# A change to a kernel

A Trainium2 kernel in Tile. Each change is traced through the code before it is run; then its result is given, and at the end why.

## The inputs

From the reference program:

~~~python
D_MODEL = 2048
BATCH = 1
SEQ = 256
DEPTH = 1
MIX_WIDTH = D_MODEL
ATTN_WIDTH = MIX_WIDTH // 2
SSM_WIDTH = MIX_WIDTH - ATTN_WIDTH
HEAD_DIM = 64
N_Q_HEADS = ATTN_WIDTH // HEAD_DIM
KV_RATIO = 8
N_KV_HEADS = N_Q_HEADS // KV_RATIO
KV_DIM = N_KV_HEADS * HEAD_DIM
WINDOW = 128
SSM_GROUP = 16
N_SSM_GROUPS = SSM_WIDTH // SSM_GROUP
STATE = 64
IN_COLS = ATTN_WIDTH + 2 * KV_DIM + SSM_WIDTH
D_FF = ((8 * D_MODEL // 3 + 255) // 256) * 256
CONV_WIDTH = 3
EPS = 1e-6
NEG = -1e30
kernel_name = "hybrid_swa_s5_convffn_sandwich_adaln"
_drawn_inputs = setup_inputs
def setup_inputs(seed: int = 0) -> dict:
    key = jax.random.key(seed)
    ks = jax.random.split(key, 32)
    nrm = jax.random.normal
    G, P, H = N_SSM_GROUPS, STATE, SSM_GROUP
    return {
        "x": nrm(ks[0], (BATCH, SEQ, D_MODEL), jnp.float32),
        "c": nrm(ks[1], (BATCH, D_MODEL), jnp.float32),
        "w_ada": nrm(ks[2], (DEPTH, D_MODEL, 6 * D_MODEL), jnp.float32) * (0.5 * D_MODEL ** -0.5),
        "b_ada": nrm(ks[3], (DEPTH, 6 * D_MODEL), jnp.float32) * 0.02,
        "g_pre_mix": 1.0 + 0.1 * nrm(ks[4], (DEPTH, D_MODEL), jnp.float32),
        "g_post_mix": 1.0 + 0.1 * nrm(ks[5], (DEPTH, D_MODEL), jnp.float32),
        "w_in": nrm(ks[6], (DEPTH, D_MODEL, IN_COLS), jnp.float32) * D_MODEL ** -0.5,
        "attn_sinks": nrm(ks[7], (DEPTH, N_Q_HEADS), jnp.float32),
        "lam_re": -0.5 + 0.01 * nrm(ks[8], (DEPTH, G, P), jnp.float32),
        "lam_im": jnp.pi * jnp.arange(P, dtype=jnp.float32)[None, None, :]
                  + 0.01 * nrm(ks[9], (DEPTH, G, P), jnp.float32),
        "log_step": jax.random.uniform(ks[10], (DEPTH, G), jnp.float32,
                                       minval=math.log(1e-3), maxval=math.log(1e-1)),
        "ssm_b_re": nrm(ks[11], (DEPTH, G, P, H), jnp.float32) * (2 * H) ** -0.5,
        "ssm_b_im": nrm(ks[12], (DEPTH, G, P, H), jnp.float32) * (2 * H) ** -0.5,
        "ssm_c_re": nrm(ks[13], (DEPTH, G, H, P), jnp.float32) * 0.5,
        "ssm_c_im": nrm(ks[14], (DEPTH, G, H, P), jnp.float32) * 0.5,
        "ssm_d": nrm(ks[15], (DEPTH, G, H), jnp.float32),
        "w_glu": nrm(ks[16], (DEPTH, SSM_WIDTH, SSM_WIDTH), jnp.float32) * SSM_WIDTH ** -0.5,
        "g_attn_out": 1.0 + 0.1 * nrm(ks[17], (DEPTH, ATTN_WIDTH), jnp.float32),
        "g_ssm_out": 1.0 + 0.1 * nrm(ks[18], (DEPTH, SSM_WIDTH), jnp.float32),
        "w_out": nrm(ks[19], (DEPTH, MIX_WIDTH, D_MODEL), jnp.float32) * MIX_WIDTH ** -0.5,
        "g_pre_ffn": 1.0 + 0.1 * nrm(ks[20], (DEPTH, D_MODEL), jnp.float32),
        "g_post_ffn": 1.0 + 0.1 * nrm(ks[21], (DEPTH, D_MODEL), jnp.float32),
        "w_up": nrm(ks[22], (DEPTH, D_MODEL, 2 * D_FF), jnp.float32) * D_MODEL ** -0.5,
        "conv_w": nrm(ks[23], (DEPTH, CONV_WIDTH, 2 * D_FF), jnp.float32) * CONV_WIDTH ** -0.5,
        "conv_b": nrm(ks[24], (DEPTH, 2 * D_FF), jnp.float32) * 0.01,
        "w_down": nrm(ks[25], (DEPTH, D_FF, D_MODEL), jnp.float32) * D_FF ** -0.5,
    }
def setup_inputs(seed=0):
    import zlib
    import numpy as np
    out = dict(_drawn_inputs(seed))
    spreads = {}
    factors = {'attn_sinks': 3.227, 'lam_re': 8.0, 'conv_b': 7.389}
    for name, (base, spread) in spreads.items():
        noise = np.random.default_rng([zlib.crc32(name.encode()), seed]).standard_normal(out[name].shape)
        drawn = base * np.exp(spread * noise) if base else spread * noise
        out[name] = __import__('jax').numpy.asarray(drawn.astype(out[name].dtype))
    for name, factor in factors.items():
        out[name] = (out[name] * factor).astype(out[name].dtype)
    return out
~~~

## The kernel

This version passes the check below. Parts that the changes do not touch are left out, as marked.

~~~python
import math
from contextlib import ExitStack
import concourse.bass as bass
import concourse.tile as tile
from concourse import mybir
from concourse._compat import with_exitstack
F32 = mybir.dt.float32
F32R = mybir.dt.float32r
AF = mybir.ActivationFunctionType
ALU = mybir.AluOpType
AX = mybir.AxisListType
PSUM = bass.MemoryType.PSUM
DRAM = bass.MemoryType.DRAM
P = 128
D = 2048
KD = D // P
S = 256
FF = 5632
KF = FF // P
HD = 64
T = 8
NC = S // T
NQ = 32
SH = 16
EPS = 1e-6
NEG = -1e30
LATE = 11
DV = (2, 3)
MAGIC = 12582912.0
TWO_PI = 2.0 * math.pi
TP1 = 6.28125
TP2 = 0.0019350051879882812
TP3 = TWO_PI - TP1 - TP2
SH_M, SC_M, GT_M, SH_F, SC_F, GT_F = range(6)
W_AT = (2, 3, 4, 5, 6, 7, 8, 9)
Z_AT = (10, 11, 12, 13, 14, 15)
ON_PE = {(v, m) for v, n in ((SH_M, KD), (GT_M, 10), (SH_F, KD)) for m in range(n)} | {(SC_M, m) for m in (0, 1, 10, 11)}
C1 = {}
_off = 0
for _n, _w in (("cT", 16), ("ident", 128), ("bT", 96), ("g_pre_mix", 16), ("g_pre_ffn", 16), ("g_post_mix", 16), ("g_post_ffn", 16),
               ("g_attn", 8), ("g_ssm", 8), ("sinks", 16), ("lam_re", 32), ("lam_im", 32), ("log_step", 32)):
    C1[_n] = (_off, _w)
    _off += _w
C1W = _off
C1A = C1["lam_re"][0]
def dap(ap, offset, dims):
    return bass.AP(tensor=ap.tensor, offset=ap.offset + offset, ap=[list(d) for d in dims])
@with_exitstack
def decoder_layer(ctx: ExitStack, tc: tile.TileContext, i, out):
    nc = tc.nc
    ctx.enter_context(tc.manual_schedule(engines={mybir.EngineType.SP}))
    V, A, G, PE = nc.vector, nc.scalar, nc.gpsimd, nc.tensor
    class in_order:
        def __init__(self, e):
            self.e, self.last = e, None
        def __getattr__(self, name):
            def call(*args, **kw):
                self.last = self.no_earlier(getattr(self.e, name)(*args, **kw))
                return self.last
            return call
        def no_earlier(self, ins):
            if self.last is not None:
                tc.add_manual_dep(ins.ins, self.last.ins.name, mybir.DependencyInfo(
                    mybir.DependencyClass.NoSync, mybir.DependencyReason.DATA), reason="order")
            return ins
    const = ctx.enter_context(tc.tile_pool(name="const", bufs=1, reuse_waits="tile"))
    rawp = ctx.enter_context(tc.tile_pool(name="rawp", bufs=6, reuse_waits="tile"))
    keep = ctx.enter_context(tc.tile_pool(name="keep", bufs=1, reuse_waits="tile"))
    dram = ctx.enter_context(tc.tile_pool(name="dram", bufs=1, space=DRAM))
    psum = ctx.enter_context(tc.tile_pool(name="psum", bufs=1, space=PSUM))
    def bank(b, name):
        return psum.tile([P, 512], F32, tag=f"b{b}", name=name)
    cnt = [0]
    def raw(src, cols, name, q=None):
        cnt[0] += 1
        t = rawp.tile([P, 2048], F32, tag="raw", name=f"{name}_{cnt[0]}")
        (q or nc.sync).dma_start(t[:, :cols], src)
        return t
    c1 = const.tile([P, C1A], F32, name="c1")
    nc.sync.dma_start(c1, i["consts"][:, :C1A])
    def col(name):
        o_, w_ = C1[name]
        return c1[:, o_:o_ + w_]
    ident = col("ident")
    def ld_x(name, tt):
        t = keep.tile([P, D], F32, tag=f"x{tt}", name=f"{name}{tt}")
        nc.sync.dma_start(t, i["x"][:, tt])
        return t
    x0 = [ld_x("x0", tt) for tt in range(2)]
    stat = const.tile([P, 64], F32, name="stat")
    neg_half = const.tile([P, 2], F32, name="neg_half")
    V.memset(neg_half, -0.5)
    ones = const.tile([P, 32], F32, name="ones")
    V.memset(ones, 1.0)
    sel = const.tile([P, 1], F32, name="sel")
    V.reduce_sum(sel, ident[:, ::32], axis=AX.X)
    csil = const.tile([P, KD], F32, name="csil")
    A.activation(csil, col("cT"), AF.Exp, scale=-1.0)
    V.tensor_scalar_add(csil, csil, 1.0)
    V.reciprocal(csil, csil)
    V.tensor_mul(csil, csil, col("cT"))
    s0 = ExitStack()
    s0.enter_context(tc.manual_schedule(engines={mybir.EngineType.Pool}))
    after = []
    ada = const.tile([P, 6 * KD], F32, name="ada")
    def ada_granule(vec, m, cbc):
        return ada_sum(vec, m, raw(i["w_ada"][vec, m], 2048, f"ada{vec}"), cbc)
    def ada_sum(vec, m, t, cbc):
        dst = ada[:, vec * KD + m:vec * KD + m + 1]
        return nc.vector.tensor_tensor_reduce(t, t, cbc, 1.0, 0.0, ALU.mult, ALU.add, accum_out=dst)
    bp1 = const.tile([P, 6 * KD], F32, name="bp1")
    V.tensor_scalar_add(bp1, col("bT"), 1.0)
    shift = const.tile([P, 2, KD], F32, name="shift")
    scale = const.tile([P, 2, KD], F32, name="scale")
    def ada_mm(ts, ps):
        for v, t in enumerate(ts):
            for kc in range(KD):
                j = kc % 4
                PE.matmul(ps[32 * j:32 * j + 32, v * P:(v + 1) * P], lhsT=csil[:, kc:kc + 1].to_broadcast([P, 32]),
                          rhs=t[:, kc * P:(kc + 1) * P], start=(kc < 4), stop=(kc >= KD - 4), tile_position=(0, 32 * j),
                          skip_group_check=True)
    def ada_cols(part, n, dst):
        for v in range(n):
            PE.matmul(dst[:, v:v + 1], lhsT=part[:, v * P:(v + 1) * P], rhs=sel, start=True, stop=True, skip_group_check=True)
    def rstd_of(dst, sums, width, n):
        V.tensor_scalar(dst, sums, 1.0 / n, EPS, ALU.mult, ALU.add)
        G.tensor_tensor(dst, dst, neg_half[:, :width], ALU.pow)
    def act_scale(dst, src, s_):
        A.activation(dst, src, AF.Copy, scale=s_)
    act = ctx.enter_context(tc.tile_pool(name="act", bufs=1, reuse_waits="tile"))
    s1 = ExitStack()
    s1p = ExitStack()
    p1 = s1.enter_context(tc.tile_pool(name="p1", bufs=1, reuse_waits="tile"))
    p2b = s1.enter_context(tc.tile_pool(name="p2b", bufs=1, reuse_waits="tile"))
    p2 = s1p.enter_context(tc.tile_pool(name="p2", bufs=1, reuse_waits="tile", side="right"))
    hT = [act.tile([P, 8, S], F32, tag=f"A{j}", name=f"hT{j}") for j in range(2)]
    cdiag = p1.tile([P, D], F32, tag="WM", name="cdiag")
# ... lines 138 to 144 left out
    xsq = p1.tile([P, 2, D], F32, tag="Z0", name="xsq")
    czd = p2.tile([P, 2048], F32, tag="X", name="czd")
# ... lines 147 to 149 left out
    t1 = p1.tile([P, 4096], F32, tag="Z1", name="t1")
    t1o = [0]
    def tmp1(*dims):
        n = math.prod(dims)
        t = t1[:, t1o[0]:t1o[0] + n]
        t1o[0] += n
        if len(dims) > 1:
            names = "abcd"[:len(dims)]
            t = t.rearrange(f"p ({' '.join(names)}) -> p {' '.join(names)}", **dict(zip(names, dims)))
        return t
# ... lines 160 to 172 left out
    def norm_rows(dst, r, ps):
        for tt in range(2):
            diag = xsq[:, 0, tt * P:(tt + 1) * P]
            V.tensor_scalar_mul(diag, ident, r[:, tt:tt + 1])
            PE.matmul(ps[:, tt * P:(tt + 1) * P], lhsT=ones[:, :1].to_broadcast([P, P]), rhs=diag, start=True, stop=True)
        A.copy(dst, ps[:, :S])
    norm_rows(rbc, stat[:, 2:4], bank(6, "ps_rn"))
    kdz = keep.tile([P, D], F32, tag="x0", name="kdz")
    cbc = [keep.tile([P, D], F32, tag="x1", name="cbc")]
    KZ = (T - 1) * SH * T
    md = dram.tile([T, SH, 8, P * T], F32, name="md")
    scA, shA, winA = {}, {}, {}
    def ld_ada(k):
        scA[k] = raw(i["w_ada"][SC_M, k], 2048, "scm")
        shA[k] = raw(i["w_ada"][SH_M, k], 2048, "shm")
    def ld_win(k):
        winA[k] = raw(i["w_in_a"][k], 1792, "win")
# ... lines 190 to 200 left out
    pwt = const.tile([P, 3, NQ, T + 1], F32, tag="pw", name="pwt")
    pw = [pwt[:, r] for r in range(3)]
    bb = p1.tile([P, 2, NQ, SH], F32, tag="bb", name="bb")
    QN = 4
    def cmul(dst, p_re, p_im, m_re, m_im, op, tmp, e=V):
        e.tensor_mul(dst, p_re, m_re)
        e.tensor_mul(tmp, p_im, m_im)
        e.tensor_tensor(dst, dst, tmp, op)
    def bp(t):
        return t.unsqueeze(3).to_broadcast([P, QN, T, SH])
    def bm(t):
        return t.unsqueeze(2).to_broadcast([P, QN, T, SH])
    W = p1.tile([P, NQ, 2, P], F32, tag="WM", name="W")
    tmp = tmp1(QN, T, SH)
    wts = {}
    def w_chunk(qc, e=G):
        qs = slice(qc * QN, (qc + 1) * QN)
        wt = wts[qc] = act.tile([P, 2, QN, T, SH], F32, tag=f"B{qc % 2}", name=f"wt{qc}")
        rr_, ri_ = pw[0][:, qs, 1:], pw[1][:, qs, 1:]
        br_, bi_ = bb[:, 0, qs], bb[:, 1, qs]
        cmul(wt[:, 0], bp(rr_), bp(ri_), bm(br_), bm(bi_), ALU.subtract, tmp, e)
        cmul(wt[:, 1], bp(rr_), bp(ri_), bm(bi_), bm(br_), ALU.add, tmp, e)
    def w_turn(qc, q2):
        wt = wts[qc]
        ps = bank(7, "ps_wt")
        for qq in range(2):
            for r in range(2):
                PE.transpose(ps[:, (qq * 2 + r) * P:(qq * 2 + r + 1) * P],
                             wt[:, r, q2 * 2 + qq].rearrange("p a b -> p (a b)"), ident)
        q = qc * QN + q2 * 2
        A.copy(W[:, q:q + 2].rearrange("p a b c -> p (a b c)"), ps)
    bd = p2b.tile([P, 2, NQ, 2 * SH], F32, tag="V", name="bd")
    G.memset(bd, 0.0)
    dd = p2.tile([P, 2, 3 * P], F32, tag="s", name="dd", bufs=2)[:, 0, :P].rearrange("p (a b) -> p a b", a=T)
    G.dma_start(dd, i["d_diag"])
    mask = p2.tile([P, 2 * P], F32, name="mask")
    G.dma_start(mask, i["mask"])
    c_in = czd[:, 0:1024].rearrange("p (a b c) -> p a b c", a=2, b=NQ)
    ld_win(1)
    nc.sync.dma_start(c_in, i["ssm_c"])
    Z = []
    def z_chunk(qc, e, ztmp):
        if qc == 0:
            Z.extend(p1.tile([P, NQ, T, SH], F32, tag=f"Z{r}", name=f"Z{r}") for r in range(2))
        qs = slice(qc * QN, (qc + 1) * QN)
        pr, pi, pn = (pw[r][:, qs, :T] for r in range(3))
        cr_, ci_ = c_in[:, 0, qs], c_in[:, 1, qs]
        cmul(Z[0][:, qs], bp(pr), bp(pi), bm(cr_), bm(ci_), ALU.subtract, ztmp, e)
        cmul(Z[1][:, qs], bp(pn), bp(pr), bm(cr_), bm(ci_), ALU.subtract, ztmp, e)
    Z_AT_G = (10, 11)
    accA = [bank(b, f"accA{b}") for b in range(7)]
    wb = {}
    def ld_winb(k4):
        wb[k4] = raw(i["w_in_b"][k4], 2048, "winb")
    def proj_a(k, cts):
        hk = hT[k // 8][:, k % 8]
        for ct in cts:
            PE.matmul(accA[ct // 2][:, (ct % 2) * S:(ct % 2 + 1) * S], lhsT=winA[k][:, ct * P:(ct + 1) * P], rhs=hk,
                      start=(k == 0 and ct % 2 == 0), stop=(k == KD - 1), skip_group_check=True)
    late_ada = [(v, m) for v in (GT_M, SC_F) for m in range(KD) if (v, m) not in ON_PE]
    late_pairs = [(GT_M, m) for m in range(KD) if (GT_M, m) in ON_PE]
    ada_in, pair_in = [], []
    def ld(n=1):
        for vec, m in late_ada[:n]:
            ada_in.append((vec, m, raw(i["w_ada"][vec, m], 2048, f"ada{vec}")))
        del late_ada[:n]
    def ldp():
        vec, m = late_pairs.pop(0)
        pair_in.append((vec, m, raw(i["w_ada"][vec, m], 2048, f"ada{vec}")))
    scn = keep.tile([P, D], F32, tag="cbc", name="scn")
    a8 = [scn[:, r * 512:(r + 1) * 512].rearrange("p (q r i) -> p q r i", q=NQ, r=2) for r in range(2)]
    adap = {}
    loads = "d d w d d w d w w d p p d p p d p p d p p d p p d g d g d g d g d".split()
    def pump(n=1):
        for what in loads[:n]:
            {"w": lambda: ld_winb(len(wb)), "p": ldp, "d": ld, "g": ld_glu}[what]()
        del loads[:n]
    wg_ = []
    def ld_glu():
        wg_.append(raw(i["w_glu"][len(wg_)], 2048, "wglu"))
    def ada_part(n):
        ps = bank(7, "ps_ada")
        sc, sh = scA.pop(n), shA.pop(n)
        if (SC_M, n) in ON_PE:
            ts = [sh, sc]
        else:
            ts = [sh]
            ada_sum(SC_M, n, sc, cbc[0])
        ada_mm(ts, ps)
        w = len(ts) * P
        part = p2.tile([P, 3 * P], F32, tag="pT", name="part", bufs=2)[:, :w]
        with tc.high_priority():
            A.copy(part, ps[:, :w])
        adap[n] = ps, part, len(ts)
    def h_col(n):
        ps, part, nt = adap.pop(n)
        res = ps[:, 2 * P:2 * P + nt]
        ada_cols(part, nt, res)
        with tc.high_priority():
            hk = hT[n // 8][:, n % 8]
            sc = res[:, 1:2] if nt > 1 else ada[:, SC_M * KD + n:SC_M * KD + n + 1]
            V.tensor_scalar(scale[:, 0, n:n + 1], sc, bp1[:, SC_M * KD + n:SC_M * KD + n + 1],
                            col("g_pre_mix")[:, n:n + 1], ALU.add, ALU.mult)
            V.tensor_add(shift[:, 0, n:n + 1], res[:, 0:1], col("bT")[:, SH_M * KD + n:SH_M * KD + n + 1])
            V.scalar_tensor_tensor(hk, hk, scale[:, 0, n:n + 1], rbc, ALU.mult, ALU.mult)
            A.activation(hk, hk, AF.Identity, bias=shift[:, 0, n:n + 1])
    def powers():
        V.tensor_mul(ang, li, dt)
        V.tensor_scalar(nn, ang, 1.0 / TWO_PI, MAGIC, ALU.mult, ALU.add)
        V.tensor_scalar_add(nn, nn, -MAGIC)
        V.scalar_tensor_tensor(rr, nn, -TP1, ang, ALU.mult, ALU.add)
        V.scalar_tensor_tensor(rr, nn, -TP2, rr, ALU.mult, ALU.add)
# ... lines 313 to 315 left out
        half_pi = const.tile([P, 1], F32, name="half_pi")
# ... lines 317 to 354 left out
    def b_half(n):
        qs = slice(n * NQ // 2, (n + 1) * NQ // 2)
        frb = fr[:, qs].unsqueeze(2).to_broadcast([P, NQ // 2, SH])
        fib = fi[:, qs].unsqueeze(2).to_broadcast([P, NQ // 2, SH])
        cmul(bb[:, 0, qs], b_re[:, qs], b_im[:, qs], frb, fib, ALU.subtract, btmp)
        cmul(bb[:, 1, qs], b_im[:, qs], b_re[:, qs], frb, fib, ALU.add, btmp)
    with tc.manual_schedule(engines={mybir.EngineType.PE}):
        sv = ExitStack()
        sv.enter_context(tc.manual_schedule(engines={mybir.EngineType.DVE, mybir.EngineType.Activation, mybir.EngineType.Pool}))
        for k in range(-1, KD):
            n = k + 1
            turn = W_AT.index(k) if k in W_AT else None
            if 1 < n < KD:
                ld_ada(n)
# ... lines 369 to 374 left out
            if k >= 0:
                proj_a(k, range(3 if k == 0 else 0, 5))
            if n < KD:
                h_col(n)
            if k == -1:
# ... lines 380 to 382 left out
                b_factor()
            elif k == 0:
                b_half(0)
                proj_a(k, range(5, 8))
            if k > 0:
                proj_a(k, range(5, 8))
                if turn is not None:
                    w_turn(turn, 0)
                proj_a(k, range(8, 11))
                if turn is not None:
                    w_turn(turn, 1)
                proj_a(k, range(11, 14))
# ... lines 395 to 416 left out
            if n == W_AT[-1] + 1:
                for g2 in range(2):
                    A.copy(bd[g2 * HD:(g2 + 1) * HD, :, :, g2 * SH:(g2 + 1) * SH], bb[g2 * HD:(g2 + 1) * HD])
                kd = p1.tile([P, P, T], F32, tag="bb", name="kd")
# ... lines 421 to 423 left out
            if n in Z_AT_G:
                if n == Z_AT_G[0]:
                    ztmpg = act.tile([P, QN, T, SH], F32, tag="B0", name="ztmpg")
# ... lines 427 to 430 left out
    def to_row(src):
        cnt[0] += 1
        row = dram.tile(list(src.shape), F32, name=f"row_{cnt[0]}")
        nc.gpsimd.dma_start(row, src)
        return row
    def row_bcast(row, dst):
        nc.gpsimd.dma_start(dst, dap(row, 0, [[0, P], [1, D]]))
        return dst
    c_row = to_row(cbc[0][:1, :])
    def split(hi, lo, src, e="av"):
        (A.copy if e[0] == "a" else V.tensor_copy)(hi, src)
        (V if e[1] == "v" else G).tensor_sub(lo, src, hi.bitcast(F32))
    def proj_held(acc, held, tt, n):
        tk = slice(tt * P, (tt + 1) * P)
        half, n2 = n // 2, n % 2
        for _, kk, nk, hi, lo, wh, wl, of in held:
            if of == half:
                for a_, b_, last in ((hi, wh, False), (hi, wl, False), (lo, wh, True)):
                    PE.matmul(acc[tt * 4 + n], lhsT=a_[:, tk], rhs=b_[:, n2 * 512:(n2 + 1) * 512],
                              start=False, stop=(kk == nk - 1 and last))
    def proj_tokens(acc, kk, nk, hi, lo, wh, wl, half, tts=(0, 1)):
        for tt in tts:
            tk = slice(tt * P, (tt + 1) * P)
            for a_, b_, first, last in ((hi, wh, True, False), (hi, wl, False, False), (lo, wh, False, True)):
                for n2 in range(2):
                    PE.matmul(acc[tt * 4 + half * 2 + n2], lhsT=a_[:, tk], rhs=b_[:, n2 * 512:(n2 + 1) * 512],
                              start=(kk == 0 and first), stop=(kk == nk - 1 and last))
    s1m = ExitStack()
    s1m.enter_context(tc.manual_schedule(engines={mybir.EngineType.PE}))
    free = V, A, G
    V, A, G = (in_order(e) for e in free)
    after.extend((V, A, G))
    def do(n=1):
        after[0].no_earlier(ada_sum(*ada_in.pop(0), cbc[0]))
        pump(n)
    parts = const.tile([P, 3, 2 * P], F32, tag="pw", name="parts")
    pairs, npair = [], [0]
    def pair():
        (vec, m, t0), (_, _, t1) = pair_in.pop(0), pair_in.pop(0)
        ps = bank(7, "ps_ada")
        ada_mm((t0, t1), ps)
        pump(2)
        part = parts[:, npair[0] % 3]
        npair[0] += 1
        A.copy(part, ps[:, :2 * P])
        pairs.append((ps[:, 2 * P:2 * P + 2], part, vec * KD + m))
    def cols():
        res, part, o = pairs.pop(0)
        ada_cols(part, 2, res)
        V.tensor_copy(ada[:, o:o + 2], res)
    accB = []
    def mm_winb(k4, kk):
        if k4 + kk == 0:
            accB.extend(bank(b, f"accB{b}") for b in (5, 6))
        wt = wb[k4]
        k = 4 * k4 + kk
        for ct in range(4):
            PE.matmul(accB[ct // 2][:, (ct % 2) * S:(ct % 2 + 1) * S], lhsT=wt[:, kk * 512 + ct * P:kk * 512 + (ct + 1) * P],
                      rhs=hT[k // 8][:, k % 8], start=(k == 0 and ct % 2 == 0), stop=(k == KD - 1), skip_group_check=True)
    uT = act.tile([P, 2, T, 4, NC], F32, tag="B0", name="uT")
    ud = dram.tile([2, T, SH, 8, 4 * NC], F32, name="ud")
    U = act.tile([P, 2, 8, 4, NC], F32, tag="B1", name="U")
    for b in range(4):
        m4 = 2 * b % 4
        (A.copy if b % 2 == 0 else V.tensor_copy)(
            uT[:, b // 2, ::-1, m4:m4 + 2].rearrange("p j m c -> p m j c"), accA[b].rearrange("p (m c j) -> p m j c", m=2, j=T))
        if b % 2:
            nc.sync.dma_start(ud[b // 2].rearrange("j h g x -> (h g) j x"), uT[:, b // 2].rearrange("p j m c -> p j (m c)"))
    def u_of(g):
        return U[:, g // 32, g % 8, g // 8 % 4]
    kT = p2.tile([P, S], F32, name="kT")
    vT = p2.tile([P, 3 * P], F32, tag="pT", name="vT", bufs=2)[:, :S]
    A.copy(kT, accA[4][:, :S])
    A.copy(vT, accA[4][:, S:])
    qT = p2.tile([P, 8, S], F32, tag="X", name="qT")
    def q_tiles(b, e):
        e(qT[:, 2 * b:2 * b + 2].rearrange("p a b -> p (a b)"), (accA[5], accA[6], *accB)[b])
# ... lines 508 to 511 left out
    vtok = p2.tile([P, 2, P], F32, name="vtok")
    def v_tok():
        ps = bank(4, "ps_vt")
        for tt in range(2):
            PE.transpose(ps[:, tt * P:(tt + 1) * P], vT[:, tt * P:(tt + 1) * P], ident)
        A.copy(vtok.rearrange("p a b -> p (a b)"), ps[:, :2 * P])
# ... lines 518 to 536 left out
    def vt(vb):
        return W[:, vb * 8:vb * 8 + 2].rearrange("p a b c -> p (a b) c")
    def v_bank(vb):
        ps = bank((2, 3, 4, 7)[vb], "ps_v")
        for b4 in range(4):
            for q4 in range(4):
                q, g2 = vb * 8 + (b4 // 2) * 4 + q4, b4 % 2
                PE.matmul(ps[32 * q4:32 * q4 + 32, b4 * P:(b4 + 1) * P], lhsT=u_of(2 * q + g2),
                          rhs=W[:, q, :, g2 * HD:(g2 + 1) * HD], start=True, stop=True, tile_position=(0, 32 * q4),
                          skip_group_check=True)
        V.tensor_copy(vt(vb).rearrange("p (q r) (g s) -> p q r g s", q=2, g=2),
                      ps.rearrange("p (q g r s) -> p q r g s", q=2, g=2, r=2))
    def v_turn(vb):
        if vb == 0:
            Vs.append(p2b.tile([P, NQ, 2, NC], F32, tag="V", name="Vs"))
        ps = bank((2, 3, 4, 7)[vb], "ps_vtr")
        for q2 in range(2):
            for r in range(2):
                PE.transpose(ps[:, (r * 2 + q2) * P:(r * 2 + q2 + 1) * P], vt(vb)[:, q2 * 2 + r], ident)
        A.copy(Vs[0][:, vb * 8:vb * 8 + 8].rearrange("p q r c -> p r q c"), ps.rearrange("p (r q c) -> p r q c", r=2, q=8))
    NB, NI = 4, NC // 4
    st1, st2 = (scn[:, 1024 + r * 512:1536 + r * 512].rearrange("p (q r i) -> p q r i", q=NQ, r=2) for r in range(2))
    steps = [0]
    def scan(n):
        XB = Vs[0].rearrange("p q r (b i) -> p q r b i", b=NB)
        for st in range(steps[0], steps[0] + n):
            if st < NI - 1:
# ... lines 564 to 568 left out
                V.tensor_add(XB[:, :, :, :, i_], s1_, s2_)
            else:
                b_ = st - NI + 2
                c_ = XB[:, :, :, b_ - 1, NI - 1:NI]
# ... lines 573 to 578 left out
    CH = NC // 2
    def x2_half(ch):
        if ch == 0:
            X2.extend(act.tile([P, NQ // 2, 2, 2, NC], F32, tag=t, name=f"X2{t}") for t in ("A0", "B0"))
            for half in range(2):
                G.memset(X2[half], 0.0)
        c0 = max(ch * CH, 1)
        for half in range(2):
            for g2 in range(2):
                rows = slice(g2 * HD, (g2 + 1) * HD)
                (V.tensor_copy if ch and g2 else A.copy)(
                    X2[half][rows, :, :, g2, c0:(ch + 1) * CH],
                    Vs[0][rows, half * 16:half * 16 + 16, :, c0 - 1:(ch + 1) * CH - 1])
    M = []
    def toeplitz():
        M.append(p1.tile([P, 8, P, 8], F32, tag="WM", name="M"))
        for g in range(0, 8, 2):
            nc.sync.dma_start(M[0][:, g:g + 2].rearrange("p g x o -> p (g x o)"),
                              md[:, :, g:g + 2].rearrange("t h g x -> (t h) (g x)"))
    ast = p2.tile([P, 8, 2, 6], F32, name="ast")
    pss, prob, pts = {}, {}, {}
    def att_scores(hp):
        pss[hp] = [bank(((0, 1), (5, 6))[hp > 3 and hp % 2][h2], "ps_s") for h2 in range(2)]
        for qs, ks, os_ in ((slice(0, P), slice(0, P), slice(0, P)), (slice(P, S), slice(0, S), slice(P, 3 * P))):
            for h2 in range(2):
                rows = slice(h2 * HD, (h2 + 1) * HD)
                PE.matmul(pss[hp][h2][:, os_], lhsT=qT[rows, hp, qs], rhs=kT[rows, ks], start=True, stop=True,
                          tile_position=(h2 * HD, 0), skip_group_check=True)
    def att_max(hp):
        if hp > 1 and hp % 3 == 2:
            s_ = prob[hp] = p1.tile([P, 2, 3 * P], F32, tag="bb", name="s_")
        else:
            s_ = prob[hp] = p2.tile([P, 2, 3 * P], F32, tag="s", name="s_", bufs=2)
        st = ast[:, hp]
        for h2 in range(2):
            sink = col("sinks")[:, hp + 8 * h2:hp + 8 * h2 + 1]
            for b, bs in ((0, slice(0, P)), (1, slice(P, 3 * P))):
                V.tensor_tensor_reduce(s_[:, h2, bs], pss[hp][h2][:, bs], mask[:, P - b * P:2 * P], HD ** -0.5, sink, ALU.add, ALU.max,
                                       accum_out=st[:, h2, 4 + b:5 + b])
        V.tensor_scalar_mul(st[:, :, 0:2], st[:, :, 4:6], -1.0)
        for h2 in range(2):
            for b, bs in ((0, slice(0, P)), (1, slice(P, 3 * P))):
                A.activation(s_[:, h2, bs], s_[:, h2, bs], AF.Exp, bias=st[:, h2, b:b + 1], accum_out=st[:, h2, 2 + b:3 + b])
            A.activation(st[:, h2, 4:6], st[:, h2, 0:2], AF.Exp, bias=col("sinks")[:, hp + 8 * h2:hp + 8 * h2 + 1])
    def att_norm(hp):
        st, s_ = ast[:, hp], prob[hp]
        V.tensor_add(st[:, :, 2:4], st[:, :, 2:4], st[:, :, 4:6])
        V.reciprocal(st[:, :, 2:4], st[:, :, 2:4])
        for h2 in range(2):
            for b, bs in ((0, slice(0, P)), (1, slice(P, 3 * P))):
                act_scale(s_[:, h2, bs], s_[:, h2, bs], st[:, h2, 2 + b:3 + b])
    def pv(hp, heads=(0, 1)):
        s_ = prob[hp]
        pT = pts.setdefault(hp, [])
        for h2 in heads:
            psp = bank((4, 3 if hp < 4 else 4 if hp < 6 else 6)[h2], "ps_p")
            for b in range(3):
                PE.transpose(psp[:, b * P:(b + 1) * P], s_[:, h2, b * P:(b + 1) * P], ident)
            pT.append(p2.tile([P, 3 * P], F32, tag="pT", name="pT", bufs=2))
            A.copy(pT[h2], psp[:, :3 * P])
    def att_out(hp):
        pT = pts.pop(hp)
        o = bank(7, "ps_o")
        for tk, kt, pb, first, last in ((slice(0, P), 0, 0, True, True), (slice(P, S), 0, 1, True, False),
                                        (slice(P, S), 1, 2, False, True)):
            for h2 in range(2):
                rows = slice(h2 * HD, (h2 + 1) * HD)
                PE.matmul(o[rows, tk], lhsT=vtok[:, kt, rows], rhs=pT[h2][:, pb * P:(pb + 1) * P], start=first, stop=last,
                          tile_position=(0, h2 * HD), skip_group_check=True)
        A.copy(qT[:, hp], o[:, :S])
    zys = []
    psy = {}
    def y_mu(yb, n4s=range(4)):
        if yb not in psy:
            psy[yb] = bank((2, 3)[yb % 2], "ps_y")
        for n4 in n4s:
            for g4 in range(4):
                g = 4 * (yb * 4 + n4) + g4
                PE.matmul(psy[yb][32 * g4:32 * g4 + 32, n4 * P:(n4 + 1) * P], lhsT=u_of(g), rhs=M[0][:, g % 8, :, g // 8], start=(n4 == 0),
                          stop=False, tile_position=(0, 32 * g4), skip_group_check=True)
    def y_cx(yb, n4s=range(4)):
        if yb == 0 and n4s[0] == 0:
            zys.append(p2b.tile([P, 2, T, 8, SH], F32, tag="V", name="zy"))
# ... lines 662 to 671 left out
    def y_block(yb, n4s=range(4)):
        y_mu(yb, n4s)
        y_cx(yb, n4s)
    def y_out(yb):
        ps = psy.pop(yb)
        n8 = (yb % 2) * 4
        V.tensor_copy(zys[0][:, yb // 2, :, n8:n8 + 4].rearrange("p j n h -> p n j h"),
                      ps.rearrange("p (n j h) -> p n j h", n=4, j=T))
    zTs = []
    def z_part(n):
        if n == 0:
            zTs.append(act.tile([P, 2, 4, NC, T], F32, tag="A1", name="zT"))
        zT = zTs[0]
        ps = bank(n % 2, "ps_z")
        for jj in range(4):
            PE.transpose(ps[:, jj * P:(jj + 1) * P], zys[0][:, n // 2, (n % 2) * 4 + jj].rearrange("p a b -> p (a b)"), ident)
        A.activation(zT[:, n // 2, :, :, (n % 2) * 4:(n % 2) * 4 + 4].rearrange("p a c j -> p (a c) j"),
                     ps.rearrange("p (j m) -> p m j", j=4), AF.Gelu_apprx_tanh)
    third = []
    def att_square(m):
        if m == 0:
            third.append(p2.tile([P, 2, 3 * P], F32, tag="s", name="s_sq", bufs=2).rearrange("p a b -> p (a b)"))
        sq_sum, scr = third[0][:, :S], third[0][:, S:2 * S]
        if m == 0:
            G.tensor_mul(sq_sum, qT[:, m], qT[:, m])
        else:
            G.tensor_mul(scr, qT[:, m], qT[:, m])
            G.tensor_add(sq_sum, sq_sum, scr)
    mh = [None, None]
    ml = [None, None]
    def sum_rows(ps, sq, m=0, first=None, last=None):
        first = m == 0 if first is None else first
        last = m == 7 if last is None else last
        for tt in range(2):
            PE.matmul(ps[:, tt:tt + 1], lhsT=sq[:, tt * P:(tt + 1) * P], rhs=ones[:, :1], start=(first and tt == 0),
                      stop=last, skip_group_check=True)
    def att_highs(m0, m1):
        if m0 == 0:
            mh[0] = [pz.tile([P, S], F32R, tag=f"mh{m}", name="mh0") for m in range(8)]
        for m in range(m0, m1):
            A.activation(mh[0][m], qT[:, m], AF.Copy, scale=col("g_attn")[:, m:m + 1])
    def att_lows(m0, m1):
        if m0 == 0:
            ml[0] = act.tile([P, 8, S], F32R, tag="A0", name="ml0")
        for m in range(m0, m1):
            V.scalar_tensor_tensor(ml[0][:, m], qT[:, m], col("g_attn")[:, m:m + 1], mh[0][m].bitcast(F32), ALU.mult,
                                   ALU.subtract)
    def B(k4, *kks):
        for kk in kks:
            mm_winb(k4, kk)
    do()
    k_half(0)
    do()
    att_scores(0)
    k_half(1)
    att_max(0)
    do(0)
    v_tok()
    B(0, 0, 1)
# ... lines 731 to 733 left out
    att_max(1)
    do(0)
    do(0)
    B(0, 2)
    att_out(0)
# ... lines 739 to 775 left out
    B(3, 2)
    do()
    pv(3)
    B(3, 3)
# ... lines 780 to 790 left out
    y_mu(1)
    do()
    att_max(5)
    y_cx(1)
# ... lines 795 to 799 left out
    cols()
    do()
    pv(4)
    att_max(6)
# ... lines 804 to 811 left out
    cols()
    do()
    y_block(3, (0, 1))
    att_norm(6)
# ... lines 816 to 822 left out
    cols()
    do()
    att_norm(7)
    zf = zTs[0].rearrange("p n m c j -> p (n m) (c j)")
    pair()
    z_part(2)
    cols()
    do()
    z_part(3)
    s1.close()
    s2 = ExitStack()
    hilo = ctx.enter_context(tc.tile_pool(name="hilo", bufs=5, reuse_waits="tile"))
    hilox = s2.enter_context(tc.tile_pool(name="hilox", bufs=3, reuse_waits="tile"))
    pz = s2.enter_context(tc.tile_pool(name="pz", bufs=1, reuse_waits="tile"))
    nhl = [0]
    def hl(src, name, last=False, e="av"):
        nhl[0] += 1
        if nhl[0] == 29:
            both = keep.tile([P, 2, 1024], F32R, tag="cbc", name=f"hl_{name}")
            h, l = both[:, 0], both[:, 1]
        else:
            pool = hilox if not last and (nhl[0] - 1) % 8 > 4 else hilo
            h = pool.tile([P, 1024], F32R, tag="hi", name=f"h_{name}")
            l = pool.tile([P, 1024], F32R, tag="lo", name=f"l_{name}")
        split(h, l, src, e)
        return h, l
    outs_, out_w = [], {}
    def ld_out():
        outs_.append(raw(i["w_out"][len(outs_)], 2048, "wout"))
    def out_hl(n):
        out_w[n // 2, n % 2] = hl(outs_[n // 2][:, (n % 2) * 1024:(n % 2 + 1) * 1024], "wout")
    ssm = act.tile([P, 8, S], F32, tag="B1", name="ssm")
    nrm = const.tile([P, 4, 2], F32, name="nrm")
    psg = {}
    def glu_mm(ct, ks=range(8)):
        if ct not in psg:
            psg[ct] = bank((0, 4, 2, 3)[ct % 4], "ps_g")
        for k in ks:
            PE.matmul(psg[ct][:, :S], lhsT=wg_[ct // 2][:, (ct % 2 * 8 + k) * P:(ct % 2 * 8 + k + 1) * P], rhs=zf[:, k],
                      start=(k == 0), stop=(k == 7))
# ... lines 863 to 871 left out
    for ct in range(8):
        if ct < 6:
            glu_mm(ct + 2)
        sg = pz.tile([P, S], F32, tag="sg", name="sg", bufs=2)
        A.activation(sg, psg.pop(ct)[:, :S], AF.Sigmoid)
        V.tensor_mul(ssm[:, ct], sg, zf[:, ct])
        if ct in (0, 1, 4, 5):
            do()
        for _ in range((0, 2, 0, 1, 1, 2, 0, 0)[ct]):
            ld_out()
        sqs[ct] = pz.tile([P, S], F32, tag="sq0" if ct == 0 else "sq", name="sqs", bufs=1 if ct == 0 else 2)
# ... lines 883 to 893 left out
            V.tensor_scalar_mul(nrm[:, 2], nrm[:, 0], EPS)
        A.activation(sqs[ct], ssm[:, ct], AF.Square)
        if 0 < ct < 7:
            G.tensor_add(sqs[0], sqs[0], sqs[ct])
        for n in ((0,), (1, 2), (3,))[ct - 5] if ct > 4 else ():
            out_hl(n)
    p3 = s2.enter_context(tc.tile_pool(name="p3", bufs=1, reuse_waits="tile"))
    TAIL = 3
    acc = [bank(b, f"mix{b}") for b in range(6)]
    held = []
    def out_proj(k, half):
        wh, wl = out_w.pop((k, half))
        args = (acc, k, KD, mh[k // 8][k % 8], ml[k // 8][:, k % 8], wh, wl, half)
        if k < KD - TAIL:
            proj_tokens(*args)
        else:
            held.append(args)
    out_proj(0, 0)
    out_hl(4)
    sum_rows(psq, sqs[0], 0, True, False)
    out_proj(1, 0)
    out_hl(5)
    sum_rows(psq, sqs[7], 7)
    V.tensor_scalar(nrm[:, 3], psq[:, :2], 1.0 / 1024, EPS, ALU.mult, ALU.add)
    V.tensor_mul(nrm[:, 3], nrm[:, 3], nrm[:, 1])
    G.tensor_tensor(nrm[:, 3], nrm[:, 3], neg_half, ALU.pow)
    diags = []
    for tt in range(2):
        diags.append(p3.tile([P, P], F32, tag="diag", name="diag", bufs=2))
        V.tensor_scalar_mul(diags[tt], ident, nrm[:, 3, tt:tt + 1])
    out_proj(2, 0)
    ps = bank(6, "r_ssm")
    for tt in range(2):
        PE.matmul(ps[:, tt * P:(tt + 1) * P], lhsT=ones[:, :1].to_broadcast([P, P]), rhs=diags[tt], start=True, stop=True)
    r_ssm = p3.tile([P, S], F32, name="r_ssm")
    A.copy(r_ssm, ps[:, :S])
    acc.extend(bank(b, f"mix{b}") for b in (6, 7))
    for k in range(3):
        out_proj(k, 1)
        out_hl(6 + k)
    mh[1] = []
    ml[1] = p3.tile([P, 8, S], F32R, tag="zh", name="ml1")
    def ssm_half(m):
        for mm in (m, m + 1):
            V.scalar_tensor_tensor(ssm[:, mm], ssm[:, mm], col("g_ssm")[:, mm:mm + 1], r_ssm, ALU.mult, ALU.mult)
            mh[1].append(pz.tile([P, S], F32R, tag=f"mh{mm}", name="mh1"))
            split(mh[1][mm], ml[1][:, mm], ssm[:, mm])
    G1 = None
    nw = 9
    for k in range(3, KD):
        while len(outs_) < min(k + 3, KD):
            ld_out()
            ld()
        while nw < min(2 * k + 6, 2 * KD):
            out_hl(nw)
            nw += 1
        out_proj(k, 0)
        out_proj(k, 1)
        if 3 < k < 8:
            ssm_half(2 * k - 8)
        if ada_in:
            do()
        if k == 9:
            x1 = [ld_x("x1", 0)]
        elif k == 13:
            wu0, wu1 = (raw(i["w_up"][0, vg], 2048, "wup") for vg in range(2))
            x1.append(ld_x("x1", 1))
        if G1 is None:
            g1c = p3.tile([P, KD], F32, name="g1c")
            V.tensor_add(g1c, ada[:, GT_M * KD:(GT_M + 1) * KD], bp1[:, GT_M * KD:(GT_M + 1) * KD])
            V.tensor_mul(g1c, g1c, col("g_post_mix"))
            G1 = []
        elif G1 is not None and len(G1) == 0 and k > 6:
            G1 = [dram.tile([P, KD], F32, name="g1_row")]
            nc.sync.dma_start(G1[0], g1c)
        elif G1 is not None and len(G1) == 1:
            G1.append(p3.tile([P, D], F32, name="G1"))
            nc.sync.dma_start(G1[1], dap(G1[0], 0, [[0, P], [1, D]]))
    G1 = G1[1]
    ld(len(late_ada))
    while ada_in:
        do()
    V.tensor_add(scale[:, 1], ada[:, SC_F * KD:(SC_F + 1) * KD], bp1[:, SC_F * KD:(SC_F + 1) * KD])
    V.tensor_mul(scale[:, 1], scale[:, 1], col("g_pre_ffn"))
    def hl_half(wu, half):
        return hl(wu[:, half * 1024:(half + 1) * 1024], "wup", True)
    def hl_up(f, vg):
        wu = raw(i["w_up"][f, vg], 2048, "wup")
        return [hl_half(wu, half) for half in range(2)]
    ups = [[hl_half(wu0, 0), hl_half(wu0, 1)], [hl_half(wu1, 0)]]
    def square_bank(pool, tt, n, acc, o):
        junk = pool.tile([P, 512], F32, tag="junk", name="junk", bufs=1)
        A.activation(junk, acc[tt * 4 + n], AF.Square, accum_out=stat[:, o + n:o + n + 1])
    def gain_bank(tt, n, acc, Gr, prod):
        V.tensor_mul(prod[:, n * 512:(n + 1) * 512], acc[tt * 4 + n], Gr[:, n * 512:(n + 1) * 512])
    def rstd_start(o, eps):
        V.reduce_sum(stat[:, o + 4:o + 5], stat[:, o:o + 3], axis=AX.X)
        V.tensor_scalar(stat[:, o + 4:o + 5], stat[:, o + 4:o + 5], 1.0 / D, eps, ALU.mult, ALU.add)
    def rstd_end(o):
        V.tensor_scalar(stat[:, o + 5:o + 6], stat[:, o + 3:o + 4], 1.0 / D, stat[:, o + 4:o + 5], ALU.mult, ALU.add)
        G.tensor_tensor(stat[:, o + 5:o + 6], stat[:, o + 5:o + 6], neg_half[:, :1], ALU.pow)
    def add_bank(tt, n, prod, dst, o):
        sl = slice(n * 512, (n + 1) * 512)
        V.scalar_tensor_tensor(dst[tt][:, sl], prod[:, sl], stat[:, o + 5:o + 6], x1[tt][:, sl], ALU.mult, ALU.add)
    def finish_rows(pool, tt, acc, Gr, dst, o, eps, store):
        cnt[0] += 1
        prod = rawp.tile([P, D], F32, tag="raw", name=f"prod_{cnt[0]}")
        for n in range(4):
            square_bank(pool, tt, n, acc, o)
            if n == 3:
                rstd_start(o, eps)
                rstd_end(o)
            gain_bank(tt, n, acc, Gr, prod)
        for n in range(4):
            if n < DV[tt]:
                add_bank(tt, n, prod, dst, o)
            else:
                sl = slice(n * 512, (n + 1) * 512)
                A.activation(prod[:, sl], prod[:, sl], AF.Copy, scale=stat[:, o + 5:o + 6])
                G.tensor_add(dst[tt][:, sl], prod[:, sl], x1[tt][:, sl])
            nc.sync.dma_start(store[tt * P:(tt + 1) * P, n * 512:(n + 1) * 512], dst[tt][:, n * 512:(n + 1) * 512])
    h2 = [act.tile([P, 4, 2, S], F32R, tag=t, name=f"h2{t}") for t in ("A1", "A0", "B0", "B1")]
    def h2_of(m):
        return h2[m // 4][:, m % 4, 0], h2[m // 4][:, m % 4, 1]
    prods = [rawp.tile([P, D], F32, tag="raw", name=f"prod{tt}") for tt in range(2)]
    psx = {}
    def x_turn(tt, n):
        psx[tt, n] = bank(tt * 4 + n, "ps_x2")
        for kk in range(4):
            k = n * 4 + kk
            PE.transpose(psx[tt, n][:, kk * P:(kk + 1) * P], x1[tt][:, k * P:(k + 1) * P], ident)
    def x_scale(tt, n):
        V.tensor_mul(prods[tt][:, n * 512:(n + 1) * 512].rearrange("p (a b) -> p a b", a=4),
                     psx[tt, n].rearrange("p (a b) -> p a b", a=4),
                     scale[:, 1, n * 4:n * 4 + 4].unsqueeze(2).to_broadcast([P, 4, P]))
    def x_split(tt, n, e):
        tk = slice(tt * P, (tt + 1) * P)
        split(h2[n][:, :, 0, tk], h2[n][:, :, 1, tk],
              prods[tt][:, n * 512:(n + 1) * 512].rearrange("p (a b) -> p a b", a=4), e)
    def up_half(ps, parts, tt, halves=(0, 1)):
        tk = slice(tt * P, (tt + 1) * P)
        pv2 = ps.rearrange("p (a b) -> p a b", a=2)
        for half in halves:
            wh, wl = parts[half]
            for k in range(8):
                kk, ks = half * 8 + k, slice(k * P, (k + 1) * P)
                PE.matmul(pv2[:, :, tk], lhsT=wh[:, ks], rhs=h2[kk // 4][:, kk % 4, :, tk], start=(tt == 0 and kk == 0),
                          stop=(kk == KD - 1), skip_group_check=True)
                PE.matmul(ps[:, tk], lhsT=wl[:, ks], rhs=h2_of(kk)[0][:, tk], start=False, stop=(kk == KD - 1),
                          skip_group_check=True)
    def up_mm(f, vg, parts):
        ps = bank((2 * f + vg) % 6, "ps_u")
        for half in range(2):
            wh, wl = parts[half]
            for k in range(8):
                kk, ks = half * 8 + k, slice(k * P, (k + 1) * P)
                PE.matmul(ps, lhsT=wh[:, ks], rhs=h2[kk // 4][:, kk % 4].rearrange("p a b -> p (a b)"), start=(kk == 0),
                          stop=(kk == KD - 1), skip_group_check=True)
                PE.matmul(ps[:, :S], lhsT=wl[:, ks], rhs=h2_of(kk)[0], start=False, stop=(kk == KD - 1), skip_group_check=True)
        return ps
    def sq(tt, n):
        square_bank(p3, tt, n, acc, 8 + 16 * tt)
    def gain(tt, n):
        gain_bank(tt, n, acc, G1, prods[tt])
    def x_add(tt, n):
        add_bank(tt, n, prods[tt], x1, 8 + 16 * tt)
# ... lines 1060 to 1120 left out
    for tt in range(2):
        for n in range(4):
            junk = p3.tile([P, 512], F32, tag="junk", name="junk", bufs=1)
# ... lines 1124 to 1129 left out
    for tt in range(2):
        diag = p3.tile([P, P], F32, tag="diag", name="diag", bufs=2)
# ... lines 1132 to 1134 left out
    p4 = ctx.enter_context(tc.tile_pool(name="p4", bufs=1, reuse_waits="tile"))
    rbc = p4.tile([P, S], F32, name="rbc")
    A.copy(rbc, ps[:, :S])
    s1m.close()
    V, A, G = free
    ffa = p4.tile([P, KF, S], F32, name="ffa")
    cw = p4.tile([P, 2, KF, 4], F32, name="cw")
    G.dma_start(cw, i["conv"])
    csum = p4.tile([P, 2, LATE, 3], F32, name="csum")
    rlate = p4.tile([P, 2, LATE], F32, name="rlate")
    blate = p4.tile([P, 2, LATE, 3], F32, name="blate")
# ... lines 1146 to 1148 left out
    def up_tile(f, vg, y):
        n_ = 2 * f + vg + 2
        if 3 < n_ < 2 * KF:
            ups.append(hl_up(n_ // 2, n_ % 2))
        ps = early.pop(0) if early else up_mm(f, vg, ups.pop(0))
        u = p4.tile([P, S], F32, tag=f"y{vg}", name="u", bufs=3)
        A.copy(u, ps[:, S:])
# ... lines 1156 to 1158 left out
        w_ = cw[:, vg, f]
        A.activation(y, u[:, :S], AF.Identity, scale=w_[:, 2:3], bias=w_[:, 3:4])
        V.scalar_tensor_tensor(y[:, 1:], u[:, :S - 1], w_[:, 1:2], y[:, 1:], ALU.mult, ALU.add)
        V.scalar_tensor_tensor(y[:, 2:], u[:, :S - 2], w_[:, 0:1], y[:, 2:], ALU.mult, ALU.add)
    def norm_h2(m):
        t = ffa[:, LATE + m]
        h, l = h2_of(m)
        V.tensor_add(t, h.bitcast(F32), l.bitcast(F32))
        V.tensor_mul(t, t, rbc)
    def shift_pair(m):
        ps = bank(7, "ps_ada")
        ada_mm([raw(i["w_ada"][SH_F, m + v], 2048, "ada") for v in range(2)], ps)
        part = parts[:, m // 2 % 3]
        A.copy(part, ps[:, :2 * P])
        return part, ps[:, 2 * P:2 * P + 2], m
    def shift_cols(part, res, m):
        ada_cols(part, 2, res)
        o = SH_F * KD + m
        V.tensor_add(shift[:, 1, m:m + 2], res, col("bT")[:, o:o + 2])
    def add_shift():
        for m in range(KD):
            h, l = h2_of(m)
            t, s_ = ffa[:, LATE + m], shift[:, 1, m:m + 1]
            A.activation(h, t, AF.Identity, bias=s_)
            V.scalar_tensor_tensor(l, t, s_, h.bitcast(F32), ALU.add, ALU.subtract)
    def late_sum(n):
        f, vg = LATE - 1 - n // 2, n % 2
        t = raw(i["w_up_t"][f, vg], 2048, "wupt")
        V.tensor_tensor_reduce(t, t, shbc[0], 1.0, 0.0, ALU.mult, ALU.add, accum_out=rlate[:, vg, f:f + 1])
        V.tensor_scalar_mul(blate[:, vg, f], csum[:, vg, f], rlate[:, vg, f:f + 1])
        y = ffa[:, KF - 1 - f if vg else f]
        V.tensor_add(y[:, :2], y[:, :2], blate[:, vg, f, :2])
        A.activation(y[:, 2:], y[:, 2:], AF.Identity, bias=blate[:, vg, f, 2:3])
        if vg:
            A.activation(y, y, AF.Gelu_apprx_tanh)
            V.tensor_mul(ffa[:, f], y, ffa[:, f])
    shbc = []
    for f in range(KF):
        if f == LATE:
            add_shift()
        for vg in range(2):
            n = 2 * f + vg
            if f < LATE:
                up_tile(f, vg, ffa[:, KF - 1 - f if vg else f])
            else:
                y = p4.tile([P, S], F32, tag=f"y{vg}", name=f"y{vg}", bufs=3)
                up_tile(f, vg, y)
                if vg == 0:
                    yv = y
            if n < 2 * LATE:
                if 1 < n < 2 + KD:
                    norm_h2(n - 2)
                if n % 2 == 0 and n < KD:
                    shp = shift_pair(n)
                elif n < KD:
                    shift_cols(*shp)
                    if n == KD - 1:
                        ps = bank(6, "ps_row")
                        PE.matmul(ps[:KD, :P], lhsT=shift[:, 1], rhs=ident, start=True, stop=True)
                        shr = p4.tile([KD, P], F32, name="shr")
                        A.copy(shr, ps[:KD, :P])
                        shbc.append(row_bcast(to_row(shr), keep.tile([P, D], F32, tag="cbc", name="shbc")))
            elif f < KF - LATE:
                for j in range((n - 2 * LATE) * 2 * LATE // (2 * KF - 4 * LATE),
                               (n + 1 - 2 * LATE) * 2 * LATE // (2 * KF - 4 * LATE)):
                    late_sum(j)
        if f >= LATE:
            A.activation(y, y, AF.Gelu_apprx_tanh)
            V.tensor_mul(ffa[:, f], y, yv)
    g2c = p4.tile([P, KD], F32, name="g2c")
    acc = [bank(b, f"dn{b}") for b in range(8)]
    held = []
    for f in range(KF):
        wd = raw(i["w_down"][f], 2048, "wdn")
        if f == 4:
            cbc2 = row_bcast(c_row, act.tile([P, D], F32, tag="A1", name="cbc2"))
        if f > 4 and f % 2 and f // 2 - 2 < KD:
            ada_granule(GT_F, f // 2 - 2, cbc2)
        if f == 2 * KD + 4:
            V.tensor_add(g2c, ada[:, GT_F * KD:], bp1[:, GT_F * KD:])
            V.tensor_mul(g2c, g2c, col("g_post_ffn"))
            G2 = row_bcast(to_row(g2c), act.tile([P, D], F32, tag="A0", name="G2"))
        fh = p4.tile([P, S], F32R, tag="y0", name="fh", bufs=3)
        fl = p4.tile([P, S], F32R, tag="y1", name="fl", bufs=3)
        split(fh, fl, ffa[:, f])
        for half in range(2):
            wh, wl = hl(wd[:, half * 1024:(half + 1) * 1024], "wdn", True)
            args = (acc, f, KF, fh, fl, wh, wl, half)
            if f < KF - 2:
                proj_tokens(*args)
            else:
                held.append(args)
    for tt in range(2):
        for n in range(4):
            proj_held(acc, held, tt, n)
    for tt in range(2):
        finish_rows(p4, tt, acc, G2, x1, 48 + 8 * tt, EPS, out)
def _layout(x, c, w_ada, b_ada, g_pre_mix, g_post_mix, w_in, attn_sinks, lam_re, lam_im, log_step, ssm_b_re, ssm_b_im,
            ssm_c_re, ssm_c_im, ssm_d, w_glu, g_attn_out, g_ssm_out, w_out, g_pre_ffn, g_post_ffn, w_up, conv_w, conv_b,
            w_down):
    import numpy as np
    a = {}
    f32 = np.float32
    def cols(v):
        return v.reshape(-1, P).T
    def rows(v):
        return v.reshape(P, KD)
    def state(v):
        return v.reshape(NQ, 2, HD).transpose(1, 2, 0).reshape(P, NQ)
# ... lines 1268 to 1272 left out
    parts = {
        "cT": c[0].reshape(P, KD), "ident": np.eye(P, dtype=f32),
        "bT": np.concatenate([(rows if v in (GT_M, GT_F) else cols)(b_ada[0][v * D:(v + 1) * D]) for v in range(6)], axis=1),
        "g_pre_mix": cols(g_pre_mix[0]),
        "g_pre_ffn": cols(g_pre_ffn[0]), "g_post_mix": rows(g_post_mix[0]), "g_post_ffn": rows(g_post_ffn[0]), "g_attn": cols(g_attn_out[0][pair]),
# ... lines 1278 to 1284 left out
    for v in range(6):
        for m in range(KD):
            w = w_ada[0][:, v * D:(v + 1) * D]
            w = (w[:, m::KD] if v in (GT_M, GT_F) else w[:, m * P:(m + 1) * P]).reshape(P, KD, P)
            ga.append((w if (v, m) in ON_PE else w.transpose(2, 1, 0)).reshape(P, D))
    a["w_ada"] = np.array(ga).reshape(6, KD, P, D)
    w = w_in[0]
# ... lines 1292 to 1294 left out
    def state4(v):
        return v.reshape(NQ, 2, HD, SH).transpose(1, 2, 0, 3).reshape(P, 1, NQ, SH)
# ... lines 1297 to 1315 left out
def kernel(**inputs):
# ... lines 1317 to 1321 left out
    for name, a in _layout(**{k: np.asarray(v) for k, v in inputs.items()}).items():
        arrays[f"in_{name}_dram"] = a
        args[name] = nc.dram_tensor(f"in_{name}_dram", a.shape, mybir.dt.from_np(a.dtype), kind="ExternalInput").ap()
    out = nc.dram_tensor("out_0_dram", (S, D), F32, kind="ExternalOutput").ap()
# ... lines 1326 to 1330 left out
~~~

## The check

Each version is built for the chip and then run in the instruction-level simulator with its race detector on. The run must end, and the outputs must be finite and agree with the reference within bounds. A version can fail by a data race, a semaphore race, a deadlock, NaN or inf, wrong values, a read of memory that it has not written, or a refusal by the build. The simulator fills memory that was never written with NaN and refuses most reads of bytes that still belong to an earlier tile. Tile gives a tile its slot at its first write; tiles of one tag take their slots in the order in which the code first writes them, while other ready work may be reordered; a deadlock over slots is found when the kernel is built.

## Change 1, to the kernel above

~~~diff
--- before.py
+++ after.py
@@ -34,7 +34,8 @@
 SH_M, SC_M, GT_M, SH_F, SC_F, GT_F = range(6)
 W_AT = (2, 3, 4, 5, 6, 7, 8, 9)
 Z_AT = (10, 11, 12, 13, 14, 15)
-ON_PE = {(v, m) for v, n in ((SH_M, KD), (GT_M, 10), (SH_F, KD)) for m in range(n)} | {(SC_M, m) for m in (0, 1, 10, 11)}
+NSH = 4
+ON_PE = {(v, m) for v, n in ((SH_M, 0), (GT_M, 0), (SH_F, NSH)) for m in range(n, 10 if v == GT_M else KD)} | {(SC_M, m) for m in (0, 1, 10, 11)}
 C1 = {}
 _off = 0
 for _n, _w in (("cT", 16), ("ident", 128), ("bT", 96), ("g_pre_mix", 16), ("g_pre_ffn", 16), ("g_post_mix", 16), ("g_post_ffn", 16),
@@ -257,7 +258,7 @@
         for ct in cts:
             PE.matmul(accA[ct // 2][:, (ct % 2) * S:(ct % 2 + 1) * S], lhsT=winA[k][:, ct * P:(ct + 1) * P], rhs=hk,
                       start=(k == 0 and ct % 2 == 0), stop=(k == KD - 1), skip_group_check=True)
-    late_ada = [(v, m) for v in (GT_M, SC_F) for m in range(KD) if (v, m) not in ON_PE]
+    late_ada = [(v, m) for v in (GT_M, SC_F, SH_F) for m in range(KD) if (v, m) not in ON_PE]
     late_pairs = [(GT_M, m) for m in range(KD) if (GT_M, m) in ON_PE]
     ada_in, pair_in = [], []
     def ld(n=1):
@@ -943,7 +944,7 @@
     for k in range(3, KD):
         while len(outs_) < min(k + 3, KD):
             ld_out()
-            ld()
+            ld(2 if k in (4, 6) else 1)
         while nw < min(2 * k + 6, 2 * KD):
             out_hl(nw)
             nw += 1
@@ -951,8 +952,9 @@
         out_proj(k, 1)
         if 3 < k < 8:
             ssm_half(2 * k - 8)
-        if ada_in:
-            do()
+        for _ in range(2 if k in (5, 7) else 1):
+            if ada_in:
+                do()
         if k == 9:
             x1 = [ld_x("x1", 0)]
         elif k == 13:
@@ -973,6 +975,7 @@
     ld(len(late_ada))
     while ada_in:
         do()
+    V.tensor_add(shift[:, 1, :NSH], ada[:, SH_F * KD:SH_F * KD + NSH], col("bT")[:, SH_F * KD:SH_F * KD + NSH])
     V.tensor_add(scale[:, 1], ada[:, SC_F * KD:(SC_F + 1) * KD], bp1[:, SC_F * KD:(SC_F + 1) * KD])
     V.tensor_mul(scale[:, 1], scale[:, 1], col("g_pre_ffn"))
     def hl_half(wu, half):
@@ -1208,11 +1211,11 @@
             if n < 2 * LATE:
                 if 1 < n < 2 + KD:
                     norm_h2(n - 2)
-                if n % 2 == 0 and n < KD:
-                    shp = shift_pair(n)
-                elif n < KD:
+                if n % 2 == 0 and n < KD - NSH:
+                    shp = shift_pair(NSH + n)
+                elif n < KD - NSH:
                     shift_cols(*shp)
-                    if n == KD - 1:
+                    if n == KD - NSH - 1:
                         ps = bank(6, "ps_row")
                         PE.matmul(ps[:KD, :P], lhsT=shift[:, 1], rhs=ident, start=True, stop=True)
                         shr = p4.tile([KD, P], F32, name="shr")
~~~

### Trace

1. Hunks in order.
   - Constants: `NSH = 4`; `ON_PE` now holds (SH_M, 0..15), (GT_M, 0..9), (SH_F, 4..15) and the four SC_M entries.
   - `late_ada` gains SH_F, so DVE columns `ada[:, 48:52]` and four `raw` tiles.
   - Mix loop: `ld(2 if k in (4, 6) else 1)`, which changes the order of `raw` loads on SP.
   - Mix loop: `do()` runs twice at k = 5 and 7, each reading `cbc[0]` (tag `x1` of `keep`).
   - After the loop: a V add into `shift[:, 1, :4]`.
   - FFN loop: `shift_pair(NSH + n)` for n < 12, with `ps_row` (bank 6) and `shbc` (tag `cbc`) now at n = 11.

2. Does the set still name the intended entries? `range(n, 10 if v == GT_M else KD)` gives SH_M range(0,16), GT_M range(0,10) and SH_F range(4,16). Only (SH_F, 0..3) leaves the set. `late_pairs` still has ten entries, matching the ten `p` tokens of `loads`. The visible half of the first two families is therefore unaltered.

3. Does the host layout follow? `_layout` is partly left out, but the deciding line is printed: `(w if (v, m) in ON_PE else w.transpose(2, 1, 0)).reshape(P, D)`. For SH_F the slice is `w[:, m*P:(m+1)*P]` as (p, kc, column). Transposed, a row is one output column and its free index is kc*128 + p. SC_F, which is not in `ON_PE`, takes the same branch and is summed against the same `cbc[0]`. Partition c then receives shift column m*128 + c, and `bT` for SH_F comes from `cols`, element m*128 + p at (p, m). The orders agree.

4. Operand widths: `dst = ada[:, vec * KD + m:...]` with vec = 3 and m = 0..3 gives columns 48..51 of 96. The added line takes `ada[:, 48:52]`, `col("bT")[:, 48:52]` and `shift[:, 1, :4]`, all [128, 4] fp32 in SBUF starting at partition 0. That is an ordinary DVE add with two SBUF inputs in one quadrant.

5. How many late items remain at the mix loop? `late_ada` grows from 6 + 16 = 22 to 26. The `loads` string has 15 `d` tokens: 6 before the first `p`, 5 among the `p` pairs, 4 after the `g`s. Those take GT_M 10..15 and SC_F 0..8, exactly as before, so nothing upstream of the loop moves. Eleven remain: SC_F 9..15 and SH_F 0..3.
   Printed `do` calls before the loop: two at the start, three `do(0)`, one after `B(3, 2)`, one after `y_mu(1)`, four after `cols()`, then four in the glu loop: 15. That equals the 15 tokens, so `ada_in` is empty at k = 3 as far as the printed lines show. Some lines there are left out.

6. Run the mix loop. `(0, 2, 0, 1, 1, 2, 0, 0)` sums to 6, so `outs_` is 6 on entry and k = 3 loads nothing. From k = 4 to 13 each trip loads one w_out.
   - k = 4: load SC_F 9, 10; one `do`; 1 pending.
   - k = 5: load SC_F 11; two `do`; 0 pending.
   - k = 6: load SC_F 12, 13; one `do`; 1 pending.
   - k = 7: load SC_F 14; two `do`; 0 pending.
   - k = 8: load and sum SC_F 15.
   - k = 9..12: load and sum SH_F 0, 1, 2, 3.
   - k = 13: nothing left; `ld` on an empty list is a no-op.

7. Is `cbc[0]` still read after its slot goes to another tile? At k = 13 `x1.append(ld_x("x1", 1))` takes tag `x1`, the slot of `cbc[0]`. Any `do()` traced after it would read an evicted tile. The last `do` is traced at k = 12, and `while ada_in: do()` finds nothing. Without the doubled calls two loads would still not be enough capacity lost: the pairs at k = 4/5 and 6/7 are what put the eleventh load at k = 12. Had up to two been pending on entry, 13 calls from k = 3 to 13 would still cover 11 + 2, and the k = 13 call stands before the load.

8. `do()` issues through `nc.vector` with a NoSync edge only to earlier V work, so the scheduler may delay a sum. Can the x1 load then overwrite `cbc[0]` early? The release of a tile depends on all its accessors, and Tile generates the waits. All these readers are traced first, so the SP load simply waits.

9. Can the six `raw` slots lock up? SP issues loads in program order. At k = 4 the unread tiles in program order are wout 6, SC_F 9 and SC_F 10: three. At k = 5, wout 7, SC_F 10 and 11: three; k = 6 again three. wout k+2 is split within trip k by `out_hl(2k+4)` and `out_hl(2k+5)`. At k = 13 only wout 15, already split, precedes `wu0` and `wu1`. No load waits for a consumer that stands behind a later load. It closes on counts.

10. Does `do()`'s `pump(1)` add loads on the doubled trips? The 33 tokens contain only d, w, p and g. The last of them is a `d`, and step 5 already spent all 15. No extra load follows.

11. Are all late columns there before use? `scale[:, 1]` reads `ada[:, 16*SC_F:...]` after the final loop, and `g1c` at k = 3 reads GT_M, whose late six are among the first 15. The new `shift` add follows all four SH_F sums. The RAW edges come from `accum_out=dst`.

12. FFN loop. n = 0: `shift_pair(4)` loads SH_F 4 and 5, in PE layout; n = 1: `shift_cols` writes `shift[:, 1, 4:6]`. n = 6: m = 10; n = 7 writes 10:12. n = 10: m = 14; n = 11 writes 14:16. Columns 0:4 come from the V add and 4:16 from six pairs, so all 16 are written. `part = parts[:, m // 2 % 3]` runs 2, 0, 1, 2, 0, 1, in range. Loading m + v never exceeds 15.

13. The condition `n == KD - NSH - 1` is 11, which is odd and below 12, so the `elif` branch is entered and the row matmul is built once. Its lhsT `shift[:, 1]` [128, 16] gives `ps[:16, :128]`, 512 bytes of bank 6. Ordinary `up_mm` tiles use banks `% 6`, thus 0..5, and `shift_pair` uses 7. Earlier bank-6 users precede it in program order, so the bank is handed on by release.

14. Does `shbc` four tiles earlier collide on tag `cbc`? The previous holder is the 29th `hl` pair, a w_out split; those matmuls, held ones included, precede the FFN. `late_sum` first reads `shbc[0]` at n ≥ 22, after n = 11. `add_shift` at f = 11 reads columns 0..15, all written by then. Parts of `up_tile` are left out, yet its call order is unchanged.

15. Raw traffic in the FFN falls by four tiles and SBUF tiles are unchanged, so no space sum is needed.

16. Weighing: no fault was found. The riskiest new access is the late read of `cbc[0]` for SH_F 3; the `do` at k = 12, before `elif k == 13` and its `ld_x("x1", 1)`, closes it. The remaining doubt lies in left-out lines that might alter the pending count. The forecast is that the version passes.

Verdict before the run: it passes the check (chance of passing: 90 in 100).

### Result

The version passed the check. It also gave the right result on a Trainium2 chip.

## Why change 1 passed

A near version deadlocked:

~~~text
DeadlockException: Deadlock detected!
Tile x11_3158 (needed by I-3159, InstDMACopy from kernel.py::88) is waiting for a slot of tag 'x1' of pool 'keep' (bufs=1); all of that tag's slots are held by cbc_188.
If the tiles on a line above must be live at the same time, raise bufs= for their tag or give some of them another tag.
  line 1328, in kernel: with tile.TileContext(nc, schedule_with_timeline_sim=True) as tc:
~~~

From that version to this one:

~~~diff
--- before.py
+++ after.py
@@ -945,5 +945,5 @@
         while len(outs_) < min(k + 3, KD):
             ld_out()
-            ld()
+            ld(2 if k in (4, 6) else 1)
         while nw < min(2 * k + 6, 2 * KD):
             out_hl(nw)
@@ -953,6 +953,7 @@
         if 3 < k < 8:
             ssm_half(2 * k - 8)
-        if ada_in:
-            do()
+        for _ in range(2 if k in (5, 7) else 1):
+            if ada_in:
+                do()
         if k == 9:
             x1 = [ld_x("x1", 0)]
~~~

The easiest place to break is the slot of tag `x1` in `keep`. `cbc[0]` holds it, every `do()` reads it, and `x1.append(ld_x("x1", 1))` at k = 13 asks for it.

Eleven late granules enter the mix loop: SC_F 9 to 15 and SH_F 0 to 3. `ld(2 if k in (4, 6) else 1)` loads them over k = 4 to 12. `for _ in range(2 if k in (5, 7) else 1)` keeps the sums level, so the last read of `cbc[0]` is traced at k = 12, before the `x1` load.

The near version has `ld()` and one `do()` per trip: ten loads and ten sums over k = 4 to 13. SH_F 3 is left for `ld(len(late_ada))` and `while ada_in`, after the `x1` load. Its message says `x11` waits for `x1`, "held by cbc_188". The closing half is likely this: SP is in `manual_schedule`, so the `raw` load of SH_F 3 stands behind that `x1` load, while its sum must read `cbc[0]` before the slot is freed. The rule comes from the code and the message.

The trace in hindsight. The forecast was right. Steps 6 and 7 decided it: recounted, eleven loads end at k = 12, and the last `do()` precedes the k = 13 load of `x1`. Step 7 has two false clauses. "Any `do()` traced after it would read an evicted tile" is false: as step 8 says, a tile is released only after all its accessors, so the `x1` load waits instead, and the near version, which has such a `do()`, was refused as a deadlock. The other is "Without the doubled calls two loads would still not be enough": without them one granule, SH_F 3, is left over. Its next clause, that the pairs "put the eleventh load at k = 12", is true. Steps 5 and 10 take `ada_in` as empty at k = 3, which rests partly on left-out lines; fifteen `d` tokens and fifteen printed `do` calls agree with it. The pass settles that doubt as far as the deadlock goes, and with it the `raw` slots of step 9 and the column order of steps 3 and 12.

To carry over. When work is added to a loop that drains a list through a tile whose slot a later load takes, count loads and reads per trip, and check that the last read is traced before that load on an in-order queue.
